# Dividing the low-part weight splitting between GpSimd and the Vector engine in the gated-delta input projection

A Trainium2 kernel in raw Bass, reviewed for correctness before it was run.

## The reference

~~~python
import jax, jax.numpy as jnp
from jax import lax
import numpy as np
import math
D_MODEL = 1024
BATCH = 1
SEQ = 512
DEPTH = 1
GRID_W = 64
Q_BLOCK = 128
ROPE_THETA = 10000.0
EPS = 1e-6
H_A = 8
QK_NOPE = 64
QK_ROPE = 32
V_DIM_A = 64
Q_LORA = 256
KV_LORA = 128
H_B = 8
KV_B = 2
HD_B = 64
D_FF = 4 * D_MODEL
PLE_DIM = 256
IN_SPLITS = [Q_LORA, KV_LORA + QK_ROPE, H_B * HD_B, KV_B * HD_B, KV_B * HD_B, D_MODEL, D_MODEL]
D_IN = sum(IN_SPLITS)
def rmsnorm(x, g):
    xf = x.astype(jnp.float32)
    y = xf * lax.rsqrt(jnp.mean(xf * xf, axis=-1, keepdims=True) + EPS)
    return (y * g.astype(jnp.float32)).astype(x.dtype)
def rope_angles(pos, dim):
    inv = ROPE_THETA ** (-jnp.arange(0, dim, 2, dtype=jnp.float32) / dim)
    return pos.astype(jnp.float32)[:, None] * inv[None, :]
def apply_rope(x, ang):
    cos = jnp.cos(ang)[None, :, None, :].astype(x.dtype)
    sin = jnp.sin(ang)[None, :, None, :].astype(x.dtype)
    x1, x2 = jnp.split(x, 2, axis=-1)
    return jnp.concatenate([x1 * cos - x2 * sin, x1 * sin + x2 * cos], axis=-1)
def blocked_attention(q, k, v):
    B, S, Hk, G, dk = q.shape
    nb = S // Q_BLOCK
    qb = q.reshape(B, nb, Q_BLOCK, Hk, G, dk).transpose(1, 0, 2, 3, 4, 5)
    def one_block(qblk):
        s = jnp.einsum("bqhgd,bkhd->bhgqk", qblk, k).astype(jnp.float32)
        pr = jax.nn.softmax(s, axis=-1).astype(v.dtype)
        return jnp.einsum("bhgqk,bkhd->bqhgd", pr, v)
    o = lax.map(one_block, qb)
    return o.transpose(1, 0, 2, 3, 4, 5).reshape(B, S, Hk * G, v.shape[-1])
def first_inputs(seed: int = 0) -> dict:
    key = jax.random.key(seed)
    ks = jax.random.split(key, 24)
    f32 = jnp.float32
    def w(k, shape, fan_in):
        return jax.random.normal(k, shape, f32) * (fan_in ** -0.5)
    def gain(k, shape):
        return 1.0 + 0.05 * jax.random.normal(k, shape, f32)
    L = DEPTH
    return {
        "x": jax.random.normal(ks[0], (BATCH, SEQ, D_MODEL), f32),
        "p": jax.random.normal(ks[1], (DEPTH, BATCH, SEQ, PLE_DIM), f32),
        "g_mix": gain(ks[2], (L, D_MODEL)),
        "w_in": w(ks[3], (L, D_MODEL, D_IN), D_MODEL),
        "g_qa": gain(ks[4], (L, Q_LORA)),
        "w_qb": w(ks[5], (L, Q_LORA, H_A * (QK_NOPE + QK_ROPE)), Q_LORA),
        "g_kva": gain(ks[6], (L, KV_LORA)),
        "w_kvb": w(ks[7], (L, KV_LORA, H_A * (QK_NOPE + V_DIM_A)), KV_LORA),
        "g_qn": gain(ks[8], (L, HD_B)),
        "g_kn": gain(ks[9], (L, HD_B)),
        "w_oa": w(ks[10], (L, H_A * V_DIM_A, D_MODEL), H_A * V_DIM_A),
        "w_ob": w(ks[11], (L, H_B * HD_B, D_MODEL), H_B * HD_B),
        "w_o": w(ks[12], (L, D_MODEL, D_MODEL), D_MODEL),
        "g_mlp": gain(ks[13], (L, D_MODEL)),
        "w_up": w(ks[14], (L, D_MODEL, D_FF), D_MODEL),
        "w_down": w(ks[15], (L, D_FF, D_MODEL), D_FF),
        "g_ple": gain(ks[16], (L, D_MODEL)),
        "w_ple_gate": w(ks[17], (L, D_MODEL, D_MODEL), D_MODEL),
        "w_ple": w(ks[18], (L, PLE_DIM, D_MODEL), PLE_DIM),
        "g_final": gain(ks[19], (D_MODEL,)),
    }
def first_block(x, p, g_mix, w_in, g_qa, w_qb, g_kva, w_kvb, g_qn, g_kn, w_oa, w_ob, w_o,
              g_mlp, w_up, w_down, g_ple, w_ple_gate, w_ple, g_final):
    B, S, D = x.shape
    ROWS = S // GRID_W
    t = jnp.arange(S)
    row = jnp.broadcast_to(jnp.arange(ROWS)[:, None], (ROWS, GRID_W)).reshape(-1)
    col = jnp.broadcast_to(jnp.arange(GRID_W)[None, :], (ROWS, GRID_W)).reshape(-1)
    ang_1d = rope_angles(t, QK_ROPE)
    ang_row = rope_angles(row, HD_B // 2)
    ang_col = rope_angles(col, HD_B // 2)
    split_idx = list(np.cumsum(IN_SPLITS)[:-1])
    scale_a = (QK_NOPE + QK_ROPE) ** -0.5
    scale_b = HD_B ** -0.5
    for i in range(DEPTH):
        h = rmsnorm(x, g_mix[i])
        z = jnp.einsum("bsd,de->bse", h, w_in[i])
        q_lat, kv_lat, qb, kb, vb, gate_a, gate_b = jnp.split(z, split_idx, axis=-1)
        cq = rmsnorm(q_lat, g_qa[i])
        qa = jnp.einsum("bsr,re->bse", cq, w_qb[i]).reshape(B, S, H_A, QK_NOPE + QK_ROPE)
        qa_nope, qa_rope = jnp.split(qa, [QK_NOPE], axis=-1)
        qa_rope = apply_rope(qa_rope, ang_1d)
        c_kv, k_pe = jnp.split(kv_lat, [KV_LORA], axis=-1)
        c_kv = rmsnorm(c_kv, g_kva[i])
        k_pe = apply_rope(k_pe[:, :, None, :], ang_1d)
        kva = jnp.einsum("bsr,re->bse", c_kv, w_kvb[i]).reshape(B, S, H_A, QK_NOPE + V_DIM_A)
        ka_nope, va = jnp.split(kva, [QK_NOPE], axis=-1)
        qa_full = (jnp.concatenate([qa_nope, qa_rope], axis=-1) * scale_a)[:, :, :, None, :]
        ka_full = jnp.concatenate([ka_nope, jnp.broadcast_to(k_pe, (B, S, H_A, QK_ROPE))], axis=-1)
        oa = blocked_attention(qa_full, ka_full, va).reshape(B, S, H_A * V_DIM_A)
        ya = jnp.einsum("bse,ed->bsd", oa, w_oa[i])
        qb = rmsnorm(qb.reshape(B, S, H_B, HD_B), g_qn[i])
        kb = rmsnorm(kb.reshape(B, S, KV_B, HD_B), g_kn[i])
        vb = vb.reshape(B, S, KV_B, HD_B)
        qr, qc = jnp.split(qb, 2, axis=-1)
        qb = jnp.concatenate([apply_rope(qr, ang_row), apply_rope(qc, ang_col)], axis=-1)
        kr, kc = jnp.split(kb, 2, axis=-1)
        kb = jnp.concatenate([apply_rope(kr, ang_row), apply_rope(kc, ang_col)], axis=-1)
        qb = (qb * scale_b).reshape(B, S, KV_B, H_B // KV_B, HD_B)
        ob = blocked_attention(qb, kb, vb).reshape(B, S, H_B * HD_B)
        yb = jnp.einsum("bse,ed->bsd", ob, w_ob[i])
        merged = jax.nn.sigmoid(gate_a) * ya + jax.nn.sigmoid(gate_b) * yb
        x = x + jnp.einsum("bsd,de->bse", merged, w_o[i])
        h2 = rmsnorm(x, g_mlp[i])
        u = jax.nn.relu(jnp.einsum("bsd,df->bsf", h2, w_up[i]))
        x = x + jnp.einsum("bsf,fd->bsd", u * u, w_down[i])
        h3 = rmsnorm(x, g_ple[i])
        gate = jax.nn.sigmoid(jnp.einsum("bsd,de->bse", h3, w_ple_gate[i]))
        x = x + gate * jnp.einsum("bsk,kd->bsd", p[i], w_ple[i])
    return rmsnorm(x, g_final)
DEPTH_2 = 2
N_A_LAYERS = DEPTH_2 // 2
N_B_LAYERS = DEPTH_2 - N_A_LAYERS
GDN_HEADS = 8
GDN_DK = 128
GDN_DV = 128
GDN_QK_WIDTH = GDN_HEADS * GDN_DK
GDN_V_WIDTH = GDN_HEADS * GDN_DV
GDN_CONV = 4
GDN_CHUNK = 64
GDN_IN_WIDTH = 2 * GDN_QK_WIDTH + 2 * GDN_V_WIDTH + 2 * GDN_HEADS
FOX_HEADS = 16
FOX_HD = 64
FOX_WIDTH = FOX_HEADS * FOX_HD
FOX_QBLOCK = 128
KV_WIDTH = 2 * FOX_WIDTH + FOX_HEADS
D_FF_2 = int(math.ceil(8 * D_MODEL / 3 / 256) * 256)
RMS_EPS = 1e-6
def rms_norm(x, w):
    xf = x.astype(jnp.float32)
    y = xf * lax.rsqrt(jnp.mean(xf * xf, axis=-1, keepdims=True) + RMS_EPS)
    return (y * w.astype(jnp.float32)).astype(x.dtype)
def l2_normalize(x):
    xf = x.astype(jnp.float32)
    return xf * lax.rsqrt(jnp.sum(xf * xf, axis=-1, keepdims=True) + RMS_EPS)
def causal_depthwise_conv_silu(x, w):
    k_width = w.shape[0]
    y = lax.conv_general_dilated(
        x, w[:, None, :].astype(x.dtype), window_strides=(1,), padding=[(k_width - 1, 0)],
        dimension_numbers=("NWC", "WIO", "NWC"), feature_group_count=x.shape[-1])
    return jax.nn.silu(y)
def gated_delta_rule_chunked(q, k, v, g, beta):
    b_sz, t_len, n_h, d_k = q.shape
    d_v = v.shape[-1]
    c = GDN_CHUNK
    n_c = t_len // c
    def to_chunks(a):
        return a.reshape(b_sz, n_c, c, n_h, *a.shape[3:]).swapaxes(2, 3)
    qc, kc, vc, gc, bc = map(to_chunks, (q, k, v, g, beta))
    G = jnp.cumsum(gc, axis=-1)
    causal = jnp.tril(jnp.ones((c, c), dtype=bool))
    strict = jnp.tril(jnp.ones((c, c), dtype=bool), -1)
    diff = G[..., :, None] - G[..., None, :]
    decay_mat = jnp.where(causal, jnp.exp(jnp.where(causal, diff, 0.0)), 0.0)
    kk = jnp.einsum("bnhcd,bnhsd->bnhcs", kc, kc)
    a_strict = jnp.where(strict, bc[..., :, None] * kk * decay_mat, 0.0)
    rhs = jnp.concatenate([bc[..., None] * kc * jnp.exp(G)[..., None], bc[..., None] * vc], axis=-1)
    sol = lax.linalg.triangular_solve(a_strict, rhs, left_side=True, lower=True, unit_diagonal=True)
    w_c, u_c = sol[..., :d_k], sol[..., d_k:]
    a_qk = jnp.einsum("bnhcd,bnhsd->bnhcs", qc, kc) * decay_mat
    g_last = G[..., -1]
    q_dec = qc * jnp.exp(G)[..., None]
    k_dec = kc * jnp.exp(g_last[..., None] - G)[..., None]
    xs = tuple(jnp.moveaxis(a, 1, 0) for a in (q_dec, k_dec, u_c, w_c, a_qk, jnp.exp(g_last)))
    def step(state, inp):
        qg, kd, u_i, w_i, a_i, gl = inp
        v_new = u_i - jnp.einsum("bhcd,bhde->bhce", w_i, state)
        o = jnp.einsum("bhcd,bhde->bhce", qg, state) + jnp.einsum("bhcs,bhse->bhce", a_i, v_new)
        state = state * gl[..., None, None] + jnp.einsum("bhcd,bhce->bhde", kd, v_new)
        return state, o
    s0 = jnp.zeros((b_sz, n_h, d_k, d_v), jnp.float32)
    _, o = lax.scan(step, s0, xs)
    return o.transpose(1, 0, 3, 2, 4).reshape(b_sz, t_len, n_h, d_v)
def gated_deltanet_mixer(h, w_in, conv_w, a_log, dt_bias, out_norm, w_out):
    b_sz, t_len, _ = h.shape
    proj = h @ w_in
    o1 = 2 * GDN_QK_WIDTH + GDN_V_WIDTH
    o2 = o1 + GDN_V_WIDTH
    qkv = causal_depthwise_conv_silu(proj[..., :o1], conv_w)
    z = proj[..., o1:o2].reshape(b_sz, t_len, GDN_HEADS, GDN_DV)
    b_logit = proj[..., o2:o2 + GDN_HEADS]
    a_in = proj[..., o2 + GDN_HEADS:]
    q = qkv[..., :GDN_QK_WIDTH].reshape(b_sz, t_len, GDN_HEADS, GDN_DK)
    k = qkv[..., GDN_QK_WIDTH:2 * GDN_QK_WIDTH].reshape(b_sz, t_len, GDN_HEADS, GDN_DK)
    v = qkv[..., 2 * GDN_QK_WIDTH:].reshape(b_sz, t_len, GDN_HEADS, GDN_DV).astype(jnp.float32)
    q = l2_normalize(q) * (GDN_DK ** -0.5)
    k = l2_normalize(k)
    beta = jax.nn.sigmoid(b_logit.astype(jnp.float32))
    g = -jnp.exp(a_log.astype(jnp.float32)) * jax.nn.softplus(
        a_in.astype(jnp.float32) + dt_bias.astype(jnp.float32))
    o = gated_delta_rule_chunked(q, k, v, g, beta).astype(h.dtype)
    o = rms_norm(o, out_norm) * jax.nn.silu(z)
    return o.reshape(b_sz, t_len, GDN_V_WIDTH) @ w_out
def shared_kv(x, kv_norm, w_kv, b_forget):
    b_sz, t_len, _ = x.shape
    kvf = rms_norm(x, kv_norm) @ w_kv
    k = kvf[..., :FOX_WIDTH].reshape(b_sz, t_len, FOX_HEADS, FOX_HD).transpose(0, 2, 1, 3)
    v = kvf[..., FOX_WIDTH:2 * FOX_WIDTH].reshape(b_sz, t_len, FOX_HEADS, FOX_HD).transpose(0, 2, 1, 3)
    f_logit = (kvf[..., 2 * FOX_WIDTH:] + b_forget).astype(jnp.float32)
    log_f_cum = jnp.cumsum(jax.nn.log_sigmoid(f_logit), axis=1).transpose(0, 2, 1)
    return k, v, log_f_cum
def forgetting_attention_mixer(h, w_q, w_o, k, v, log_f_cum):
    b_sz, t_len, _ = h.shape
    q = (h @ w_q).reshape(b_sz, t_len, FOX_HEADS, FOX_HD).transpose(0, 2, 1, 3)
    scale = FOX_HD ** -0.5
    outs = []
    for blk in range(t_len // FOX_QBLOCK):
        s0 = blk * FOX_QBLOCK
        e = s0 + FOX_QBLOCK
        s = jnp.einsum("bhqd,bhkd->bhqk", q[:, :, s0:e], k[:, :, :e]).astype(jnp.float32) * scale
        s = s + log_f_cum[:, :, s0:e, None] - log_f_cum[:, :, None, :e]
        mask = (s0 + jnp.arange(FOX_QBLOCK))[:, None] >= jnp.arange(e)[None, :]
        p = jax.nn.softmax(jnp.where(mask, s, -jnp.inf), axis=-1)
        outs.append(jnp.einsum("bhqk,bhkd->bhqd", p.astype(v.dtype), v[:, :, :e]))
    o = jnp.concatenate(outs, axis=2)
    return o.transpose(0, 2, 1, 3).reshape(b_sz, t_len, FOX_WIDTH) @ w_o
def swiglu(h, w_in, w_out):
    gu = h @ w_in
    return (jax.nn.silu(gu[..., :D_FF_2]) * gu[..., D_FF_2:]) @ w_out
def second_inputs(seed: int = 0) -> dict:
    key = jax.random.key(seed)
    ks = jax.random.split(key, 20)
    f32 = jnp.float32
    def w(k, shape, fan_in):
        return jax.random.normal(k, shape, f32) * (fan_in ** -0.5)
    def gain(k, shape):
        return 1.0 + 0.1 * jax.random.normal(k, shape, f32)
    x = jax.random.normal(ks[0], (BATCH, SEQ, D_MODEL), f32)
    a_init = jax.random.uniform(ks[9], (N_A_LAYERS, GDN_HEADS), f32, 1.0, 16.0)
    dt = jnp.exp(jax.random.uniform(ks[10], (N_A_LAYERS, GDN_HEADS), f32, math.log(1e-3), math.log(0.1)))
    return {
        "x": x,
        "pre_mix_norm": gain(ks[1], (DEPTH_2, D_MODEL)),
        "post_mix_norm": gain(ks[2], (DEPTH_2, D_MODEL)),
        "pre_ffn_norm": gain(ks[3], (DEPTH_2, D_MODEL)),
        "post_ffn_norm": gain(ks[4], (DEPTH_2, D_MODEL)),
        "w_ffn_in": w(ks[5], (DEPTH_2, D_MODEL, 2 * D_FF_2), D_MODEL),
        "w_ffn_out": w(ks[6], (DEPTH_2, D_FF_2, D_MODEL), D_FF_2),
        "gdn_w_in": w(ks[7], (N_A_LAYERS, D_MODEL, GDN_IN_WIDTH), D_MODEL),
        "gdn_conv": w(ks[8], (N_A_LAYERS, GDN_CONV, 2 * GDN_QK_WIDTH + GDN_V_WIDTH), GDN_CONV),
        "gdn_a_log": jnp.log(a_init),
        "gdn_dt_bias": dt + jnp.log(-jnp.expm1(-dt)),
        "gdn_out_norm": gain(ks[11], (N_A_LAYERS, GDN_DV)),
        "gdn_w_out": w(ks[12], (N_A_LAYERS, GDN_V_WIDTH, D_MODEL), GDN_V_WIDTH),
        "kv_norm": gain(ks[13], (D_MODEL,)),
        "w_kv": w(ks[14], (D_MODEL, KV_WIDTH), D_MODEL),
        "b_forget": 2.0 + 0.5 * jax.random.normal(ks[15], (FOX_HEADS,), f32),
        "fox_w_q": w(ks[16], (N_B_LAYERS, D_MODEL, FOX_WIDTH), D_MODEL),
        "fox_w_o": w(ks[17], (N_B_LAYERS, FOX_WIDTH, D_MODEL), FOX_WIDTH),
    }
def second_block(x, pre_mix_norm, post_mix_norm, pre_ffn_norm, post_ffn_norm, w_ffn_in, w_ffn_out,
              gdn_w_in, gdn_conv, gdn_a_log, gdn_dt_bias, gdn_out_norm, gdn_w_out,
              kv_norm, w_kv, b_forget, fox_w_q, fox_w_o):
    k_sh = v_sh = c_sh = None
    for layer in range(DEPTH_2):
        h = rms_norm(x, pre_mix_norm[layer])
        if layer < N_A_LAYERS:
            i = layer
            mix = gated_deltanet_mixer(h, gdn_w_in[i], gdn_conv[i], gdn_a_log[i], gdn_dt_bias[i],
                                       gdn_out_norm[i], gdn_w_out[i])
        else:
            i = layer - N_A_LAYERS
            if i == 0:
                k_sh, v_sh, c_sh = shared_kv(x, kv_norm, w_kv, b_forget)
            mix = forgetting_attention_mixer(h, fox_w_q[i], fox_w_o[i], k_sh, v_sh, c_sh)
        x = x + rms_norm(mix, post_mix_norm[layer])
        f = swiglu(rms_norm(x, pre_ffn_norm[layer]), w_ffn_in[layer], w_ffn_out[layer])
        x = x + rms_norm(f, post_ffn_norm[layer])
    return x
def setup_inputs(seed=0):
    out = dict(first_inputs(seed))
    for name, value in second_inputs(seed + 1).items():
        if name != "x":
            out[name + "_2"] = value
    return out
def reference(
    x, p, g_mix, w_in, g_qa, w_qb, g_kva, w_kvb, g_qn, g_kn, w_oa, w_ob, w_o, g_mlp, w_up,
    w_down, g_ple, w_ple_gate, w_ple, g_final, pre_mix_norm_2, post_mix_norm_2, pre_ffn_norm_2,
    post_ffn_norm_2, w_ffn_in_2, w_ffn_out_2, gdn_w_in_2, gdn_conv_2, gdn_a_log_2,
    gdn_dt_bias_2, gdn_out_norm_2, gdn_w_out_2, kv_norm_2, w_kv_2, b_forget_2, fox_w_q_2,
    fox_w_o_2,
):
    x = first_block(
        x, p, g_mix, w_in, g_qa, w_qb, g_kva, w_kvb, g_qn, g_kn, w_oa, w_ob, w_o, g_mlp, w_up,
        w_down, g_ple, w_ple_gate, w_ple, g_final,
    )
    return second_block(
        x, pre_mix_norm_2, post_mix_norm_2, pre_ffn_norm_2, post_ffn_norm_2, w_ffn_in_2,
        w_ffn_out_2, gdn_w_in_2, gdn_conv_2, gdn_a_log_2, gdn_dt_bias_2, gdn_out_norm_2,
        gdn_w_out_2, kv_norm_2, w_kv_2, b_forget_2, fox_w_q_2, fox_w_o_2,
    )
_drawn_inputs = setup_inputs
def setup_inputs(seed=0):
    import zlib
    import numpy as np
    out = dict(_drawn_inputs(seed))
    spreads = {}
    factors = {'g_mix': 4.895, 'g_qa': 8.0, 'g_kva': 5.612, 'g_qn': 8.0, 'g_kn': 8.0, 'g_ple': 25.83}
    for name, (base, spread) in spreads.items():
        noise = np.random.default_rng([zlib.crc32(name.encode()), seed]).standard_normal(out[name].shape)
        drawn = base * np.exp(spread * noise) if base else spread * noise
        out[name] = __import__('jax').numpy.asarray(drawn.astype(out[name].dtype))
    for name, factor in factors.items():
        out[name] = (out[name] * factor).astype(out[name].dtype)
    return out
~~~

## The kernel before

This version passed the check below.

Parts that the change does not touch are left out, as marked.

~~~python
import numpy as np
P = 128
T = 512
TT = T // P
D = 1024
DT = D // P
EPS = 1e-6
GRID_W = 64
ROPE_THETA = 10000.0
HEADS = 8
NOPE, ROPE, DV_A = 64, 32, 64
DQ_A = NOPE + ROPE
Q_LORA, KV_LORA = 256, 128
HD_B, KV_B = 64, 2
D_FF = 4 * D
COL_QLAT, COL_KV = 0, Q_LORA
COL_QB = COL_KV + KV_LORA + ROPE
COL_KB = COL_QB + HEADS * HD_B
COL_VB = COL_KB + KV_B * HD_B
COL_GATES = COL_VB + KV_B * HD_B
GH = 8
GDN_QKV = 3 * GH * P
FOX_HEADS, FOX_HD = 16, 64
D_FF2 = 2816
CHUNK = 2048
SOLVE = 32
EXPONENT_LIMIT = 40.0
NEG = -1.0e30
GAIN_ROWS = [("g_mix", 8), ("g_qa", 2), ("g_kva", 1), ("g_mlp", 8), ("g_ple", 8), ("g_final", 8),
             ("pre_mix_norm_2", 16), ("post_mix_norm_2", 16), ("pre_ffn_norm_2", 16),
             ("post_ffn_norm_2", 16), ("kv_norm_2", 8), ("gdn_out_norm_2", 1)]
GAIN_AT = {}
# ... lines 33 to 38 left out
N_GAINS = _row + 2
CONV_TAPS = 4
N_CONV = CONV_TAPS * 3 * GH
CONST_AT = {}
# ... lines 43 to 47 left out
N_CONST = _col
N_SMALL_CONST = CONST_AT["earlier"][0]
# ... lines 50 to 91 left out
class Stage:
# ... lines 93 to 95 left out
    def sem(self, name):
        s = self.stack.enter_context(self.nc.semaphore(f"{self.label}_{name}"))
        self.sems.append(s)
        return s
    def sbuf(self, name, shape, dtype):
        return self.stack.enter_context(self.nc.sbuf_tensor(f"{self.label}_{name}", shape, dtype))
# ... lines 102 to 115 left out
class Weights:
    def __init__(self, nc, enter, plan, packed):
# ... lines 118 to 121 left out
        self.raw = enter(nc.sbuf_tensor("weights_raw", [P, 2, CHUNK], f32))
        self.high = enter(nc.sbuf_tensor("weights_high", [P, 2, CHUNK], f32r))
        self.low = enter(nc.sbuf_tensor("weights_low", [P, 2, CHUNK], f32r))
        self.loaded = [enter(nc.semaphore(f"weights_loaded_{s}")) for s in range(2)]
        self.high_ready = enter(nc.semaphore("weights_high_ready"))
        self.low_ready = enter(nc.semaphore("weights_low_ready"))
        self.products = enter(nc.semaphore("products_done"))
# ... lines 129 to 272 left out
WEIGHTS = ("w_in", "w_qb", "w_kvb", "w_oa", "w_ob", "w_o", "w_up", "w_down", "w_ple", "w_ple_gate", "gdn_w_in_2",
# ... lines 274 to 276 left out
def gain_columns(inputs):
# ... lines 278 to 280 left out
    for name in ("g_qn", "g_kn"):
        out[:, GAIN_AT[name]] = np.tile(inputs[name].reshape(HD_B), 2)
    return out
def build_program(nc, w, plan, constants, tables, out):
# ... lines 285 to 288 left out
    ALU, ACT, AX = mybir.AluOpType, mybir.ActivationFunctionType, mybir.AxisListType
# ... lines 290 to 294 left out
    with ctx:
        weights = Weights(nc, enter, plan, w["weights"])
        const = enter(nc.sbuf_tensor("const", [P, N_SMALL_CONST], f32))
        gains = enter(nc.sbuf_tensor("gains", [P, N_GAINS], f32))
        conv = enter(nc.sbuf_tensor("conv", [P, N_CONV], f32))
        x = enter(nc.sbuf_tensor("x_stream", [P, DT, T], f32))
        square_sum = enter(nc.sbuf_tensor("square_sum", [P, T], f32))
        psum = enter(nc.psum_tensor("psum", [P, 8, T], f32))
# ... lines 303 to 528 left out
        def block_one(memory):
            keep_one = memory.enter_context
            gates = keep_one(nc.sbuf_tensor("gates", [P, 2 * DT, T], f32))
            split = keep_one(nc.sbuf_tensor("block1_split", [P, 2, DT, T], f32r))
            attn = ExitStack()
            with attn:
                def keep(name, shape, dtype=f32):
                    return attn.enter_context(nc.sbuf_tensor(name, shape, dtype))
# ... lines 537 to 542 left out
                k_pe = until_rope.enter_context(nc.sbuf_tensor("k_pe", [P, T], f32))
                with ExitStack() as latents:
                    q_lat = latents.enter_context(nc.sbuf_tensor("q_lat", [P, 2, T], f32))
                    kv_lat = latents.enter_context(nc.sbuf_tensor("kv_lat", [P, 1, T], f32))
# ... lines 547 to 554 left out
            with nc.sbuf_tensor("merged", [P, 2, DT, T], f32r) as merged:
# ... lines 556 to 1516 left out
                            last.then_inc(turned, 1)
                        if tokens is not None:
                            turn(0)
                            turn(1)
                        pe.wait_ge(weights.low_ready, start + 1)
                        high, low = weights.parts(Chunk(start), DT)
                        for k in range(DT):
                            if tokens is not None:
                                pe.wait_ge(low_done, k + 1)
                            for m in range(2):
                                sl = slice(m * P, (m + 1) * P)
                                last = product(psum[:, out_bank[m], :], (high[:, k, sl], low[:, k, sl]),
                                               (split[:, 0, k, :], split[:, 1, k, :]), k == 0, k == DT - 1)
                                if k == DT - 1:
                                    last.then_inc(weights.products, 1)
                            if tokens is not None and k + 2 < DT:
                                turn(k + 2)
                        for c in range(1, chunks):
                            pe.wait_ge(weights.low_ready, start + c + 1)
                            for m in range(2):
                                whole_tile(start + c, m, out_bank[2 * c + m], split)
                        closing.tensor(pe)
                    @block.scalar
                    def _(act):
                        if tokens is not None:
                            for k in range(DT):
                                act.wait_ge(turned, k + 1)
                                nc.scalar.copy(split[:, 0, k, :], psum[:, 6 + k % 2, :]).then_inc(high_ready, 1)
                        weights.split_high(act, Chunk(start + 1))
                        for c in range(chunks):
                            closing.square(act, 2 * c)
                            closing.square(act, 2 * c + 1)
                            if c + 2 <= chunks:
                                weights.split_high(act, Chunk(start + c + 2))
                        closing.scalar(act)
                    @block.vector
                    def _(dve):
                        if tokens is not None:
                            for k in range(DT):
                                dve.wait_ge(high_ready, k + 1)
                                nc.vector.tensor_tensor(out=split[:, 1, k, :], in0=psum[:, 6 + k % 2, :],
                                                        in1=split[:, 0, k, :].bitcast(f32), op=ALU.subtract).then_inc(low_done, 1)
                        weights.split_low_vector(dve, start + 1)
                        for c in range(chunks):
                            for m in (2 * c, 2 * c + 1):
                                if m >= 1:
                                    closing.accumulate(dve, m)
                            if c + 2 <= chunks:
                                weights.split_low_vector(dve, start + c + 2)
                        closing.vector(dve)
        def swiglu(label, entry, split, gain_after, last_layer):
            start = weights.start[label]
            f_tiles, down_chunks = D_FF2 // P, D_FF2 // 256
            out_bank = (6, 7, 2, 3, 4, 5, 0, 1)
            with stage(label) as s:
                entry = entry(s)
                hidden = s.sbuf("hidden", [P, 2, f_tiles, T], f32r)
                gate = s.sbuf("gate", [P, 2, T], f32)
                tanh = s.sbuf("tanh", [P, 2, T], f32)
                gated = s.sbuf("gated", [P, 2, T], f32)
                inner = s.sbuf("inner", [P, 2, T], f32)
                gate_ready, tanh_ready, gated_ready, inner_ready, high_ready, hidden_ready = [s.sem(n) for n in (
                    "gate_ready", "tanh_ready", "gated_ready", "inner_ready", "high_ready", "hidden_ready")]
                stat = entry.stat
                last_tiles = weights.tiles_before[start + f_tiles + down_chunks - 1]
                closing = Closing(s, gain_after, out_bank, last_tiles, (gate, tanh, (gated, inner), entry.factor, stat),
                                  stat[:, 3, :], last_layer)
                def bank_of(f):
                    return 2 * (f % 3)
                with nc.Block() as block:
                    @block.sync
                    def _(sp):
                        weights.load_for(sp, label)
                        closing.sync(sp)
                    @block.tensor
                    def _(pe):
                        entry.sum_squares(pe)
                        first_tiles(pe, entry, start, (0, 1))
                        entry.spread_factor(pe)
                        for f in range(1, f_tiles):
                            pe.wait_ge(weights.low_ready, start + f + 1)
                            if f >= 3:
                                pe.wait_ge(gate_ready, f - 2)
                            whole_tile(start + f, 0, bank_of(f), split)
                            if f >= 3:
                                pe.wait_ge(inner_ready, f - 2)
                            whole_tile(start + f, 1, bank_of(f) + 1, split)
                        for c in range(down_chunks):
                            pe.wait_ge(weights.low_ready, start + f_tiles + c + 1)
                            high, low = weights.parts(Chunk(start + f_tiles + c), 2)
                            pe.wait_ge(hidden_ready, 2 * c + 2)
                            for m in range(DT):
                                if c == 0:
                                    if m < 2:
                                        pe.wait_ge(entry.factor_ready, 1)
                                    else:
                                        pe.wait_ge((gate_ready, inner_ready)[m % 2], f_tiles - 3 + m // 2)
                                sl = slice(m * P, (m + 1) * P)
                                for k in range(2):
                                    last = product(psum[:, out_bank[m], :], (high[:, k, sl], low[:, k, sl]),
                                                   (hidden[:, 0, 2 * c + k, :], hidden[:, 1, 2 * c + k, :]),
                                                   c == k == 0, c == down_chunks - 1 and k == 1)
                                last.then_inc(weights.products, 1)
                        closing.tensor(pe)
                    @block.scalar
                    def _(act):
                        entry.scalar(act)
                        weights.split_high(act, Chunk(start + 1))
                        entry.copy_factor(act)
                        for f in range(f_tiles):
                            act.wait_ge(gate_ready, f + 1)
                            if f >= 2:
                                act.wait_ge(gated_ready, f - 1)
                            nc.scalar.activation(tanh[:, f % 2, :], gate[:, f % 2, :], ACT.Tanh, scale=0.5).then_inc(tanh_ready, 1)
                            act.wait_ge(inner_ready, f + 1)
                            nc.scalar.copy(hidden[:, 0, f, :], inner[:, f % 2, :]).then_inc(high_ready, 1)
                            weights.split_high(act, Chunk(start + f + 2))
                        for c in range(down_chunks - 1):
                            weights.split_high(act, Chunk(start + f_tiles + c + 2))
                        for m in range(DT):
                            closing.square(act, m)
                        closing.scalar(act)
                    @block.gpsimd
                    def _(pool):
                        closing.gpsimd(pool)
                    @block.vector
                    def _(dve):
                        entry.vector(dve)
                        dve.wait_ge(entry.mean, 1)
                        nc.vector.tensor_scalar(stat[:, 3, :], stat[:, 0, :], EPS, None, ALU.mult)
                        weights.split_low_vector(dve, start + 1)
                        dve.wait_ge(entry.factor_ready, 1)
                        for f in range(f_tiles):
                            bank = bank_of(f)
                            dve.wait_ge(weights.products, weights.tiles_before[start + f] + 1)
                            if f >= 2:
                                dve.wait_ge(tanh_ready, f - 1)
                            nc.vector.tensor_tensor(out=gate[:, f % 2, :], in0=psum[:, bank, :], in1=entry.factor[:],
                                                    op=ALU.mult).then_inc(gate_ready, 1)
                            dve.wait_ge(tanh_ready, f + 1)
                            if f >= 2:
                                dve.wait_ge(inner_ready, f - 1)
                            nc.vector.scalar_tensor_tensor(out=gated[:, f % 2, :], in0=tanh[:, f % 2, :], scalar=1.0,
                                                           in1=gate[:, f % 2, :], op0=ALU.add, op1=ALU.mult).then_inc(gated_ready, 1)
                            dve.wait_ge(weights.products, weights.tiles_before[start + f] + 2)
                            dve.wait_ge(gated_ready, f + 1)
                            if f >= 2:
                                dve.wait_ge(hidden_ready, f - 1)
                            nc.vector.scalar_tensor_tensor(out=inner[:, f % 2, :], in0=gated[:, f % 2, :], scalar=0.5,
                                                           in1=psum[:, bank + 1, :], op0=ALU.mult, op1=ALU.mult).then_inc(inner_ready, 1)
                            dve.wait_ge(high_ready, f + 1)
                            nc.vector.tensor_tensor(out=hidden[:, 1, f, :], in0=inner[:, f % 2, :],
                                                    in1=hidden[:, 0, f, :].bitcast(f32), op=ALU.subtract).then_inc(hidden_ready, 1)
                            weights.split_low_vector(dve, start + f + 2)
                        for c in range(down_chunks - 1):
                            weights.split_low_vector(dve, start + f_tiles + c + 2)
                        for m in range(1, DT):
                            closing.accumulate(dve, m)
                        closing.vector(dve)
        def copy_to(target, scale=None):
            def finish(bank, tile):
                if scale is None:
                    return nc.vector.tensor_copy(target[:, ds(tile, 1), :], psum[:, bank:bank + 1, :])
                return nc.vector.tensor_scalar(target[:, ds(tile, 1), :], psum[:, bank:bank + 1, :], scale, None, ALU.mult)
            return finish
        def gdn_project(norm, split, qkv, z2, lower, columns, scratch, kept):
            start = weights.start["gdn_in"]
            order = [GH + i for i in range(GH)] + [i for i in range(GH)] + [2 * GH + i for i in range(GH)]
            n_tiles = len(order)
            z_chunk = start + 1 + n_tiles // 2
            vector_low_from = start + 1 + n_tiles // 2 - 3
            NH = TT * GH
            to_rows, solver_rows, inverse_out, inverse_t_out, written = kept
            def chunk_of(o):
                return start + o // 2 + (1 if o >= 2 else 0)
            def tile_done(o):
                return weights.tiles_before[chunk_of(o)] + o % 2 + 1
            def gate_done(side, j):
                return weights.tiles_before[z_chunk + 2 * side + 1] + j + 1
            with stage("gdn_in") as s:
                norm = norm(s)
                mixed = s.sbuf("mixed", [P, 2, T], f32)
                tanh = s.sbuf("tanh", [P, 2, T], f32)
                squares = s.sbuf("squares", [P, 2, T], f32)
                decay = s.sbuf("decay", [P, GH, P], f32)
                grown = s.sbuf("grown", [P, 2, GH, P], f32)
                masks = s.sbuf("masks", [P, 2, P], f32)
                gate_gain = s.sbuf("gate_gain", [P, P], f32)
                head_row = s.sbuf("head_row", [P, 3, GH], f32)
                raw = s.sbuf("raw", [P, 4, TT, 2 * GH], f32)
                work = s.sbuf("work", [P, 3, NH], f32)
                rows_sb = s.sbuf("rows_sb", [NH, 2, P], f32)
                y, size, e, sp = [raw[:, n, :, :] for n in range(4)]
                log_k, log_q, g = [work[:, n, :] for n in range(3)]
                G, C, R1, R2, minus_e1, e_key, e_last, half_beta = [columns[:, n, :] for n in range(8)]
                by_head = "p (n h) -> p n h"
                (bank_free, tap_done, convolved, tanh_ready, activated, z_read, squared, square_summed, consts_in, col_dve, col_act, col_pe,
                 rows_written, diff_ready, diff_exp, kk_done, lower_ready, solver_in, made, taken, eye_in, rows_at) = [s.sem(n) for n in (
                    "bank_free", "tap_done", "convolved", "tanh_ready", "activated", "z_read", "squared", "square_summed", "consts_in",
                    "col_dve", "col_act", "col_pe", "rows_written", "diff_ready", "diff_exp", "kk_done", "lower_ready", "solver_in",
                    "made", "taken", "eye_in", "rows_at")]
                grown_in = [s.sem(f"grown_in_{n}") for n in range(2)]
                blocks_out = s.sem("blocks_out")
                M, X, step_product = [scratch[:, 2 * n:2 * n + 2, :].rearrange("p a (b c) -> p (a b) c", c=SOLVE) for n in range(3)]
                def per_chunk(m):
                    return m.rearrange(by_head, n=TT)
                with nc.Block() as block:
                    @block.sync
                    def _(sp_):
                        at = CONST_AT["earlier"][0]
                        sp_.dma_start(masks[:].rearrange("p n c -> p (n c)"), constants[:, at:at + 2 * P]).then_inc(consts_in, 16)
                        sp_.dma_start(gate_gain[:], w["gate_gain"]).then_inc(consts_in, 16)
                        sp_.dma_start(head_row[:, 0:2, :], w["head_rows"]).then_inc(consts_in, 16)
                        for n in range(start + 2, start + 10):
                            weights.load(sp_, n)
                        sp_.wait_ge(col_dve, 12)
                        sp_.dma_start(to_rows[0], rows_sb[:, 0, :]).then_inc(rows_written, 16)
                        weights.load(sp_, start + 10)
                        sp_.wait_ge(rows_written, 16)
                        for n in range(TT):
                            if n >= 2:
                                sp_.wait_ge(diff_ready, n - 1)
                            sp_.dma_start(grown[:, n % 2, :, :].rearrange("p h t -> p (h t)"),
                                          to_rows[0, n * GH:(n + 1) * GH, :].rearrange("(o h) t -> o (h t)", o=1).broadcast_to([P, GH * P])
                                          ).then_inc(grown_in[n % 2], 16)
                            if n < 2:
                                weights.load(sp_, start + 11 + n)
                        for n in range(TT):
                            sp_.wait_ge(lower_ready, 2 * n + 2)
                            for r in range(4):
                                at = slice(r * SOLVE, (r + 1) * SOLVE)
                                sp_.dma_start(solver_rows[n, r].rearrange("h s t -> s h t"), lower[at, n, :, at]).then_inc(blocks_out, 16)
                            if n == 1:
                                weights.load(sp_, start + 13)
                        at = CONST_AT["eye"][0]
                        sp_.dma_start(X.rearrange("p a b -> p (a b)"), constants[:, at:at + SOLVE * SOLVE]).then_inc(eye_in, 16)
                        sp_.wait_ge(blocks_out, 16 * 4 * TT)
                        sp_.dma_start(M.rearrange("p a b -> p (a b)"), solver_rows.rearrange("n r h s t -> (n r h) (s t)")).then_inc(solver_in, 16)
                        weights.load(sp_, start + 14)
                        weights.load(sp_, start + 15)
                        sp_.wait_ge(col_dve, 17)
                        sp_.dma_start(to_rows[1], rows_sb[:, 1, :]).then_inc(written, 16)
                        for n in range(start + 16, weights.end("gdn_in") + 2):
                            weights.load(sp_, n)
                        sp_.wait_ge(taken, SOLVE - 1)
                        sp_.dma_start(inverse_out.rearrange("n r h i c -> (n r h) (i c)"), X.rearrange("p a b -> p (a b)")).then_inc(written, 16)
                        sp_.wait_ge(made, SOLVE)
                        sp_.dma_start(inverse_t_out.rearrange("n r h c i -> (n r h) (c i)"),
                                      step_product.rearrange("p a b -> p (a b)")).then_inc(written, 16)
                    @block.tensor
                    def _(pe):
                        def sum_of_squares(i, first_col):
                            pe.wait_ge(squared, i + 1)
                            for n in range(TT):
                                at = first_col + n * GH + i % GH
                                last = nc.tensor.matmul(psum[:, 5, at:at + 1], squares[:, i % 2, n * P:(n + 1) * P], ones,
                                                        start=True, stop=True)
                            last.then_inc(square_summed, 1)
                        def key_key(n):
                            for half in range(2):
                                if n >= 1:
                                    pe.wait_ge(lower_ready, 2 * (n - 1) + half + 1)
                                for i in range(4):
                                    k = qkv[:, GH + 4 * half + i, n * P:(n + 1) * P]
                                    last = nc.tensor.matmul(psum[:, 6 + half, i * P:(i + 1) * P], k, k, start=True, stop=True)
                                last.then_inc(kk_done, 1)
                        norm.tensor(pe)
                        pe.wait_ge(weights.low_ready, start + 1)
                        high, low = weights.parts(Chunk(start), DT)
                        for k in range(DT):
                            norm.wait_tile(pe, k)
                            for m in range(2):
                                sl = slice(m * P, (m + 1) * P)
                                last = product(psum[:, m, :], (high[:, k, sl], low[:, k, sl]),
                                               (split[:, 0, k, :], split[:, 1, k, :]), k == 0, k == DT - 1)
                                if k == DT - 1:
                                    last.then_inc(weights.products, 1)
                        pe.wait_ge(weights.low_ready, start + 2)
                        high, low = weights.parts(Chunk(start + 1), DT)
                        for j in range(TT):
                            for k in range(DT):
                                token = [split[:, n, k, j * P:(j + 1) * P] for n in range(2)]
                                last = product(psum[:, 4, j * 2 * GH:(j + 1) * 2 * GH], token, (high[:, k, :], low[:, k, :]),
                                               k == 0, k == DT - 1)
                        last.then_inc(weights.products, 1)
                        for o in range(2, n_tiles):
                            if o % 2 == 0:
                                pe.wait_ge(weights.low_ready, chunk_of(o) + 1)
                            if o >= 4:
                                pe.wait_ge(bank_free, o - 3)
                            whole_tile(chunk_of(o), o % 2, o % 4, split)
                            if 2 <= o < GH + 2:
                                sum_of_squares(o - 2, 0)
                            if o == GH + 4:
                                pe.wait_ge(col_dve, 6)
                                nc.tensor.matmul(psum[:, 4, 2 * NH:3 * NH], masks[:, 0, :], g, start=True, stop=True)
                                nc.tensor.matmul(psum[:, 4, 3 * NH:4 * NH], ones.broadcast_to([P, P]), g, start=True, stop=True).then_inc(col_pe, 1)
                            if o == GH + 5:
                                pe.wait_ge(col_dve, 9)
                                nc.tensor.transpose(psum[0:NH, 5, P:2 * P], R1, identity).then_inc(col_pe, 1)
                            if GH + 6 <= o < 2 * GH + 6:
                                if o == GH + 6:
                                    pe.wait_ge(col_dve, 12)
                                sum_of_squares(GH + o - GH - 6, 2 * NH)
                            if 2 * GH + 1 <= o < 2 * GH + 1 + TT:
                                key_key(o - 2 * GH - 1)
                        pe.wait_ge(col_dve, 16)
                        nc.tensor.transpose(psum[0:NH, 5, 3 * P:4 * P], R2, identity).then_inc(col_pe, 1)
                        for side in range(2):
                            for half in range(2):
                                chunk = z_chunk + 2 * side + half
                                pe.wait_ge(weights.low_ready, chunk + 1)
                                parts = weights.parts(Chunk(chunk), 4)
                                for j in range(TT):
                                    if half == 0:
                                        if side == 0:
                                            pe.wait_ge(bank_free, n_tiles - 3 + j)
                                        else:
                                            pe.wait_ge(z_read, j + 1)
                                    for k in range(4):
                                        a = 4 * half + k
                                        token = [split[:, n, a, j * P:(j + 1) * P] for n in range(2)]
                                        last = product(psum[:, j, :], token, [p[:, k, :] for p in parts], a == 0, a == DT - 1)
                                    last.then_inc(weights.products, 1)
                    @block.scalar
                    def _(act):
                        norm.scalar(act)
                        weights.split_high(act, Chunk(start + 1))
                        for o in range(n_tiles):
                            tile = order[o]
                            act.wait_ge(weights.products, tile_done(o))
                            if o >= 2:
                                act.wait_ge(activated, o - 1)
                            nc.scalar.activation(mixed[:, o % 2, :], psum[:, o % 4, :], ACT.Copy,
                                                 scale=conv[:, tile + 3 * n_tiles:tile + 3 * n_tiles + 1]).then_inc(tap_done, 1)
                            if o % 2 and o >= 2:
                                weights.split_high(act, Chunk(chunk_of(o) + 2))
                            if o in (1, 2):
                                weights.split_high(act, Chunk(start + o + 1))
                            act.wait_ge(bank_free, o + 1)
                            nc.scalar.activation(tanh[:, o % 2, :], mixed[:, o % 2, :], ACT.Tanh, scale=0.5).then_inc(tanh_ready, 1)
# ... lines 1858 to 1882 left out
                        for side in range(2):
                            for j in range(TT):
                                o = n_tiles + TT * side + j
                                act.wait_ge(weights.products, gate_done(side, j))
                                act.wait_ge(activated, o - 1)
# ... lines 1888 to 1893 left out
                    def _(pool):
                        norm.gpsimd(pool)
                        for n in range(start + 1, vector_low_from):
                            weights.split_low(pool, Chunk(n))
                    @block.vector
                    def _(dve):
# ... lines 1900 to 1931 left out
                        def column_step(o):
# ... lines 1933 to 1976 left out
                            if o == 2 * GH + 6:
                                dve.wait_ge(square_summed, 2 * GH)
                                nc.vector.tensor_scalar(log_q, psum[:, 5, 2 * NH:3 * NH], 4.0 * EPS, None, ALU.add).then_inc(col_dve, 2)
                            if o == n_tiles - 1:
                                dve.wait_ge(col_act, 5)
                                nc.vector.scalar_tensor_tensor(out=R2, in0=log_q, scalar=-0.5, in1=G, op0=ALU.mult, op1=ALU.add).then_inc(col_dve, 2)
                        done = 0
                        for o in range(n_tiles):
                            tile = order[o]
                            dve.wait_ge(tap_done, o + 1)
                            for tap in (2, 1, 0):
                                back = 3 - tap
                                if tap < 2:
                                    dve.wait_ge(convolved, 2 * o + back - 1)
                                at = tile + tap * n_tiles
                                nc.vector.scalar_tensor_tensor(
                                    out=mixed[:, o % 2, back:T], in0=psum[:, o % 4, 0:T - back], scalar=conv[:, at:at + 1],
# ... lines 1994 to 1998 left out
                            c = chunk_of(o) + 2
                            if o % 2 and o >= 2 and c >= vector_low_from:
                                if c == vector_low_from:
                                    dve.wait_ge(weights.low_ready, vector_low_from)
                                weights.split_low_vector(dve, c)
                        for side in range(2):
                            for j in range(TT):
                                o = n_tiles + TT * side + j
                                dve.wait_ge(tanh_ready, o + 1)
                                dve.wait_ge(activated, o - 1)
# ... lines 2009 to 2031 left out
        def gdn_chain(qkv, z2, lower, columns, kept):
            NH = TT * GH
# ... lines 2034 to 2482 left out
        def fox_rows(f_raw, minus_c, minus_c_in):
            with stage("fox_rows") as s:
# ... lines 2485 to 2488 left out
                kept = nc.dram_tensor("minus_c_rows", (FOX_HEADS, T), f32, kind="Internal").ap()
# ... lines 2490 to 2517 left out
        def block_two():
            with ExitStack() as gdn:
                def keep(name, shape, dtype=f32):
                    return gdn.enter_context(nc.sbuf_tensor(name, shape, dtype))
# ... lines 2522 to 2525 left out
                kept = [nc.dram_tensor(name, shape, f32, kind="Internal").ap() for name, shape in (
                    ("gdn_rows", (2, TT * GH, P)), ("gdn_blocks", (TT, 4, GH, SOLVE, SOLVE)),
                    ("gdn_inverse", (TT, 4, GH, SOLVE, SOLVE)), ("gdn_inverse_t", (TT, 4, GH, SOLVE, SOLVE)))]
                kept.append(gdn.enter_context(nc.semaphore("gdn_kept_written")))
                with nc.sbuf_tensor("gdn_scratch", [P, 6, T], f32) as scratch, nc.sbuf_tensor("gdn_split", [P, 2, DT, T], f32r) as split:
# ... lines 2531 to 2533 left out
                with nc.sbuf_tensor("gdn_out_split", [P, 2, DT, T], f32r) as split:
                    project_and_add("gdn_out", split, lambda t: gain("post_mix_norm_2", t), tokens=z2)
            def feed_forward(layer):
                with nc.sbuf_tensor(f"ffn_split{layer}", [P, 2, DT, T], f32r) as split:
# ... lines 2538 to 2540 left out
            with ExitStack() as fox:
                def keep_fox(name, shape, dtype=f32):
                    return fox.enter_context(nc.sbuf_tensor(name, shape, dtype))
# ... lines 2544 to 2548 left out
                minus_c_in = fox.enter_context(nc.semaphore("minus_c_loaded"))
                with nc.sbuf_tensor("fox_f_raw", [FOX_HEADS, T], f32) as f_raw:
# ... lines 2551 to 2561 left out
def kernel(**inputs):
# ... lines 2563 to 2568 left out
    laid_out = {
# ... lines 2570 to 2574 left out
        "head_rows": np.tile(np.stack([inputs["gdn_a_log_2"][0], inputs["gdn_dt_bias_2"][0]])[None], (P, 1, 1)),
        "gate_gain": np.tile(inputs["gdn_out_norm_2"].reshape(1, P), (P, 1)),
# ... lines 2577 to 2579 left out
    for name, value in laid_out.items():
        a = np.ascontiguousarray(value)
        arrays[f"in_{name}"] = a
        handles[name] = nc.dram_tensor(f"in_{name}", a.shape, mybir.dt.from_np(a.dtype), kind="ExternalInput").ap()
    arrays["shape_constants"] = shape_constants()
    arrays["rope_tables"] = rope_tables()
    constants = nc.dram_tensor("shape_constants", (P, N_CONST), mybir.dt.float32, kind="ExternalInput").ap()
    tables = nc.dram_tensor("rope_tables", (4, P, T), mybir.dt.float32, kind="ExternalInput").ap()
    out = nc.dram_tensor("out", (P, DT, T), mybir.dt.float32, kind="ExternalOutput").ap()
# ... lines 2589 to 2593 left out
~~~

## The change

Each weight chunk is split into a rounded high part on the Scalar engine and a low remainder on either GpSimd or the Vector engine, and the Tensor engine multiplies with both. In the `gdn_in` stage GpSimd used to make the low parts of chunks `start + 1` to `start + 9`, and the Vector engine took over from `start + 10`. The handover moves to `start + 4`, so GpSimd keeps three chunks and the Vector engine makes `start+4` to `start+9` too, inside its convolution loop. The aim is to take the slower elementwise engine off the path that feeds the matmuls.

~~~diff
--- before.py
+++ after.py
@@ -1683,9 +1683,9 @@
             start = weights.start["gdn_in"]
             order = [GH + i for i in range(GH)] + [i for i in range(GH)] + [2 * GH + i for i in range(GH)]
             n_tiles = len(order)
             z_chunk = start + 1 + n_tiles // 2
-            vector_low_from = start + 1 + n_tiles // 2 - 3
+            vector_low_from = start + 4
             NH = TT * GH
             to_rows, solver_rows, inverse_out, inverse_t_out, written = kept
             def chunk_of(o):
                 return start + o // 2 + (1 if o >= 2 else 0)
~~~

## The check

The check is the build for the chip, then a run in the instruction-level simulator with its race detector on. The run must end, and the outputs must be finite and agree with the reference within bounds. The ways it can end:

A. it passes
B. a data race: two accesses to the same memory (SBUF, PSUM or DRAM) that nothing orders, a PSUM bank conflict among them
C. a semaphore race: a wait that different increments can meet, or an increment or clear that is not ordered with a wait and can change what the wait sees
D. deadlock or hang: instructions wait on each other for ever, whether the build finds the cycle, the simulator stops, or the run times out
E. NaN or inf turns up in an output or on the way
F. wrong values: finite, but they differ from the reference by more than the check allows
G. a read of memory that was never written or still holds another tile's data, or an access out of bounds
H. the build refuses the kernel: no space, an operand or instruction that the hardware rules do not allow, or a check of the builder such as low-precision accumulation
I. the chip stops the program with an error

## The review, before the run

With `GH = 8`, `n_tiles = 24` and `z_chunk = start + 13`. The old handover was `start + 10`; the new one is `start + 4`.

**Coverage of chunks.** GpSimd runs `for n in range(start + 1, vector_low_from)`, which is now `start+1`, `+2` and `+3`. The Vector loop splits `c = chunk_of(o) + 2` at odd `o >= 2`, so `c = start + o//2 + 3`. That gives `start+4` at `o = 3`, `start+5` at `o = 5`, up to `start+14` at `o = 23`. No chunk is missed or done twice. `start + 4` is the lowest value that works, because a lower one would leave `start+3` to nobody.

**Increment order on `low_ready`.** Two engines increment it. At `o = 3`, `c == vector_low_from` holds and the Vector engine runs `dve.wait_ge(weights.low_ready, vector_low_from)`. GpSimd's last increment, for `start+3`, takes the count to exactly `start+4`. The Vector increments therefore come strictly after, and each value still names one chunk. The same wait orders the writes of `low` slots: GpSimd `start+2`/`+3`, then Vector `start+4`/`+5`.

**Slot reuse.** Chunk `c` overwrites the `low` slot of chunk `c - 2 = chunk_of(o)`. At odd `o` the Vector engine has passed `tap_done >= o + 1`. The Scalar engine gave that after `products >= tile_done(o)`, so both tiles of the chunk are multiplied. The helper's body is hidden, but chunks `+10` to `+14` already used it in this position.

**High part.** At `o = 3` the Scalar engine issues `split_high(start+4)` after its copy and before `act.wait_ge(bank_free, o + 1)`. For the high part the Vector engine needs only that prefix of the Scalar trip. Scalar trip `o-1` cannot depend on Vector trip `o`, which itself starts on `tap_done` from Scalar trip `o`. There is no cycle.

**First handover.** GpSimd's `start+3` needs `split_high(start+3)`, issued at Scalar trip 2, and the products of `start+1`, which PE finishes before `o = 2`. Neither needs Vector trip 3.

**PE against Vector.** At even `o`, PE needs chunk `start + o//2 + 1`, now split at the end of Vector trip `o - 3`. PE 6 needs trip 3, PE 12 needs trip 9, PE 14 needs trip 11, PE 16 needs trip 13. Previously `bank_free` already demanded the taps of trip `o - 4`. From PE 18 on nothing changes.

**DMA queue.** Loads `start+2` to `+9` precede `sp_.wait_ge(col_dve, 12)`, so every newly moved chunk can be loaded without that wait. If, as is likely, `load(n)` waits for the low part of `n - 2`, `start+10` needs Vector trip 11 and `start+11` needs trip 13. The `grown` broadcast for `n = 1` sits behind the latter. It is used only after `rows_sb` is made, which should be trip 13 or later.

**Least trust: `column_step`, mostly hidden.** A Vector wait for `col_pe >= 1`, posted by PE at `o = 12`, would deadlock if placed in trip 9 ahead of that trip's split, because PE 12 now needs that split. The visible placement argues against this: the second `square_summed` wait is at trip 22, after PE 21. PE asks for `col_dve` 6, 9 and 12 at `o` = 12, 13 and 14, so a matching Vector wait at 12 or later is natural. The wait for the first eight square sums, posted at PE 9, needs Vector splits only through trip 7.

**Numerics and operands.** It is the same fp32 subtraction through a helper already used in this stage. Shapes match, since `start+4` to `start+9` are ordinary two-tile chunks; the narrow one, `start+1`, stays on GpSimd. No memory is added. The Trainium skill's page "GPSIMD Engine Reference" puts two-input elementwise work at about half the Vector engine's speed, so the motive is sound; port contention there costs time only.

Chances: A 90%, B 2%, C 2%, D 4%, E 0.5%, F 0.5%, G 0.5%, H 0.5%, I 0%.

Forecast: A.

## The result

The version passed the check. It also gave the right result on a Trainium2 chip.

## An earlier try

An earlier version of this change deadlocked:

~~~text
DeadlockException: Deadlock detected!
simulate(): machine quiescent with 47 timeline(s) still parked — deadlock:
  core 0 I-6771: parked on SemWait { wait: SyncWait { sync_type: semaphore, id: 103, ant_name: Some("weights_low_ready"), wait_mode: sem_ge_imm, wait_value: Some(63), wait_reg: None }, receive_overhead_ns: 0 }
  core 0 I-7004: parked on DeviceAcquire { device: Engine { engine: PE, component: WAIT_STAGE }, role: OTHER, parts: DeviceParts { mask: 65535, mode: 0 } }
  core 0 I-7004: parked on SemWait { wait: SyncWait { sync_type: semaphore, id: 103, ant_name: Some("weights_low_ready"), wait_mode: sem_ge_imm, wait_value: Some(63), wait_reg: None }, receive_overhead_ns: 29 }
  core 0 I-7005: parked on DeviceAcquire { device: Engine { engine: PE, component: WAIT_STAGE }, role: OTHER, parts: DeviceParts { mask: 65535, mode: 0 } }
  core 0 I-7006: parked on DeviceAcquire { device: Engine { engine: PE, component: WAIT_STAGE }, role: OTHER, parts: DeviceParts { mask: 65535, mode: 0 } }
  core 0 I-7007: parked on DeviceAcquire { device: Engine { engine: PE, component: WAIT_STAGE }, role: OTHER, parts: DeviceParts { mask: 65535, mode: 0 } }
[cut]
~~~

From that version to this one:

~~~diff
--- before.py
+++ after.py
@@ -1678,19 +1678,19 @@
                 if scale is None:
                     return nc.vector.tensor_copy(target[:, ds(tile, 1), :], psum[:, bank:bank + 1, :])
                 return nc.vector.tensor_scalar(target[:, ds(tile, 1), :], psum[:, bank:bank + 1, :], scale, None, ALU.mult)
             return finish
         def gdn_project(norm, split, qkv, z2, lower, columns, scratch, kept):
             start = weights.start["gdn_in"]
             order = [GH + i for i in range(GH)] + [i for i in range(GH)] + [2 * GH + i for i in range(GH)]
             n_tiles = len(order)
             z_chunk = start + 1 + n_tiles // 2
-            vector_low_from = start + 2
+            vector_low_from = start + 4
             NH = TT * GH
             to_rows, solver_rows, inverse_out, inverse_t_out, written = kept
             def chunk_of(o):
                 return start + o // 2 + (1 if o >= 2 else 0)
             def tile_done(o):
                 return weights.tiles_before[chunk_of(o)] + o % 2 + 1
             def gate_done(side, j):
                 return weights.tiles_before[z_chunk + 2 * side + 1] + j + 1
             with stage("gdn_in") as s:
~~~

## Why

The change moves one number, and it holds because that number is the first chunk the Vector loop ever reaches. With `GH = 8`, `n_tiles` is 24. The loop sets `c = chunk_of(o) + 2` and splits when `o % 2 and o >= 2`. The first such trip is `o = 3`, where `chunk_of(3)` is `start + 2` and `c` is `start + 4`. GpSimd runs `for n in range(start + 1, vector_low_from)`, which is now `start+1`, `+2` and `+3`. The two ranges meet with no gap and no overlap.

The earlier try shows the slip. With `vector_low_from = start + 2`, GpSimd made only `start+1`, and the Vector loop still began at `start + 4`. Nobody made `start+2` and `start+3`.

The order there is as follows. The waiter is PE at the top of trip 2, before its tile: `pe.wait_ge(weights.low_ready, chunk_of(o) + 1)` asks for `start+3`. GpSimd had brought the count to `start+2`. The next increment is the Vector split at the end of trip 3. That trip begins with `dve.wait_ge(tap_done, o + 1)`, which Scalar gives only after PE has done tile 3. PE therefore waits on an increment that stands behind its own later tile.

The tool text agrees: PE is parked on `weights_low_ready` with `wait_value: Some(63)`. That is `start+3` if `start` is 60. Counting the first block's weights in full chunks of `CHUNK = 2048` gives 13+1+1+2+2+4+16+16+1+4 = 60. The packing code is left out, so this is an estimate. I-6771 waits for the same value; its engine is not printed.

`start + 3` (not run) would leave one chunk unsplit. By the visible waits, the Vector increment for `start+4` would raise the count to `start+4`, the value PE awaits at trip 4 for `start+3`. PE could then read the older low part in that slot.

The second risky place is the counter shared by two engines. `low_ready` names chunks only if increments arrive in chunk order. `dve.wait_ge(weights.low_ready, vector_low_from)` holds the Vector engine until the count is `start+4`, which is GpSimd's last increment. By the visible waits it is needed: `tap_done >= 4` proves only that chunk `start+2` was used, so GpSimd could still be working on `start+3`. The wait stands under `c == vector_low_from`, so any value below `start + 4` would also skip it.

The third is slot reuse. Chunk `c` takes the slot of `c - 2 = chunk_of(o)`. At odd `o`, `tap_done` already implies that both tiles of that chunk are multiplied.

The fourth is new back pressure on PE. At even `o` from 6 to 16, PE now needs chunk `start + o//2 + 1`, which Vector trip `o - 3` splits. By the visible waits that trip depends on PE tile `o - 3`, which is earlier, so they form no cycle. The hidden `column_step` could have added one through a wait on a later PE step; the pass rules that out.

The evidence does not settle whether the change saves time, nor what the bodies of `load`, `split_high` and `split_low_vector` wait for.

## On a chip

This version also gave the right result on a Trainium2 chip, so the values are not left open for that run; its speed is not shown. The Trainium skill's page "SBUF — State Buffer" says a Vector instruction with two SBUF inputs and a GpSimd instruction that reads SBUF block one another through an exclusive port lock, which costs time; whether this change removes any of that was not measured.

## The review in hindsight

The forecast was right. The deciding step was to enumerate both producers with real numbers: GpSimd makes `start+1` to `start+3`, and the Vector loop makes `start+4` at `o = 3` and upward. From that the review concluded: "`start + 4` is the lowest value that works, because a lower one would leave `start+3` to nobody." The earlier try at `start + 2` bears this out: it left two chunks without a producer and parked PE on `low_ready`.

The review also found the reason the handover wait fires: `c == vector_low_from` holds exactly at `o = 3`, so the increments stay in chunk order. Its table of PE trips against Vector trips is correct.

The place it trusted least, `column_step`, was a reasonable choice, since most of those lines are left out above; the pass closes it. No real flaw stands out.

## What to carry to other kernels

When a boundary moves work between two engines, list the indices each loop actually reaches and check that the ranges meet. A loop with a fixed lead, such as `chunk_of(o) + 2` from `o = 3`, has a lowest index that no choice of the boundary can lower, and a boundary below it leaves items that nobody makes. Check also that a handover wait guarded by equality with the boundary is reached at all. When the consumer feeds the loop that produces for it, a missing item can show up as a deadlock; with a counter that other items also raise, it can instead let the consumer read stale data.
